# A change to a kernel

A Trainium2 kernel in raw Bass. Each change is traced through the code before it is run; then its result is given, and at the end why.

## The inputs

From the reference program:

~~~python
D_MODEL = 1024
BATCH = 1
SEQ = 512
DEPTH = 2
N_MIXERS = 2
EPS = 1e-6
POOL_WINDOWS = (2, 4, 8, 16)
N_POOL_GROUPS = len(POOL_WINDOWS)
POOL_GROUP_DIM = D_MODEL // N_POOL_GROUPS
HEAD_DIM = 64
N_HEADS = D_MODEL // HEAD_DIM
D_ATTN = N_HEADS * HEAD_DIM
ATTN_PATTERNS = ((128, 1), (512, 4), (2048, 16))
N_ATTN_GROUPS = len(ATTN_PATTERNS)
HEAD_GROUPS = tuple(N_HEADS // N_ATTN_GROUPS + (1 if g < N_HEADS % N_ATTN_GROUPS else 0) for g in range(N_ATTN_GROUPS))
ROPE_THETA = 10000.0
D_FF = -(-8 * D_MODEL // (3 * 256)) * 256
N_POOL_LAYERS = (DEPTH + 1) // 2
N_ATTN_LAYERS = DEPTH // 2
NEG_INF = -1e30
MIX_WIDTH = D_MODEL
SGU_CHUNK = 128
SGU_WIDTH = MIX_WIDTH // 2
SGU_GROUPS = 4
SGU_GROUP_DIM = SGU_WIDTH // SGU_GROUPS
ATT_WIDTH = MIX_WIDTH - SGU_WIDTH
ATT_HEAD_DIM = 64
ATT_HEADS = ATT_WIDTH // ATT_HEAD_DIM
IDX_HEADS = 4
IDX_HEAD_DIM = 64
TOPK_MAX = 256
ROPE_THETA_2 = 500000.0
ROPE_FRACTION = 4
D_FF_2 = 2816
Q_BLOCK = 128
RMS_EPS = 1e-6
def setup_inputs(seed=0):
    out = dict(first_inputs(seed))
    for name, value in second_inputs(seed + 1).items():
        if name != "x":
            out[name + "_2"] = value
    return out
def setup_inputs(seed=0):
    import zlib
    import numpy as np
    out = dict(_drawn_inputs(seed))
    spreads = {}
    factors = {'ada_b_2': 3.999,
     'norm_ffn1_2': 8.0,
     'norm_mix_2': 6.584,
     'sgu_b_2': 8.0,
     'norm_ffn2_2': 8.0,
     'final_norm_2': 2.73}
    for name, (base, spread) in spreads.items():
        noise = np.random.default_rng([zlib.crc32(name.encode()), seed]).standard_normal(out[name].shape)
        drawn = base * np.exp(spread * noise) if base else spread * noise
        out[name] = __import__('jax').numpy.asarray(drawn.astype(out[name].dtype))
    for name, factor in factors.items():
        out[name] = (out[name] * factor).astype(out[name].dtype)
    return out
~~~

## The kernel

This version passes the check below. Parts that the changes do not touch are left out, as marked.

~~~python
from contextlib import ExitStack
import numpy as np
import concourse.bass as bass
from concourse import mybir
P = 128
S = 512
D = 1024
KC = D // P
NB = S // P
DFF = 2816
NF = DFF // P
HD = 64
EPS = 1e-6
NEG = -1e30
TAKEN = -3e38
SLAB = 1024
RAW = 4
SPL = 2
F32 = mybir.dt.float32
FR = mybir.dt.float32r
# ... lines 21 to 25 left out
HEAD_GROUPS = ((0, 6), (6, 11), (11, 16))
TOPK = 128
SGU_GROUPS = 4
IDX_HEADS = 4
N_MOD = 9
# ... lines 31 to 38 left out
TRI = [64 * b * (b + 1) for b in range(NB + 1)]
PT_BLOCKS = 3 * (NB - 1) + NB
def constants():
    ident = np.eye(P, dtype=np.float32)
# ... lines 43 to 60 left out
    masks = np.zeros((4, P, TRI[NB]), np.float32)
    for n, rule in enumerate(rules):
        bias = np.where(rule, 0.0, NEG).astype(np.float32)
# ... lines 64 to 81 left out
        step = 2.0 ** (e - bits + 1)
# ... lines 83 to 87 left out
def program(nc, x, norm_mix, norm_ffn, norm_final, pool_w_in, pool_w_group, pool_scale, pool_w_out,
# ... lines 89 to 91 left out
    with ExitStack() as ctx:
# ... lines 93 to 95 left out
        def place(name, shape, dt=F32, at=None):
            size = int(np.prod(shape[1:])) * 4
            if at is None:
                at = cursor[0]
                cursor[0] += (size + 31) // 32 * 32
                assert cursor[0] <= arena_at + 212480, (name, cursor[0] - arena_at)
            return nc.alloc_sbuf_tensor_at(name, shape, dt, offset=at)
        xT = place("xT", [P, KC, S])
        h_hi = place("h_hi", [P, KC, S], FR)
        h_lo = place("h_lo", [P, KC, S], FR)
# ... lines 106 to 120 left out
        work = place("work", [P, 4, S])
        vec = place("vec", [P, N_VEC])
        adab = place("adab", [P, 2 * N_MOD * KC])
        mod = place("mod", [P, 2 * N_MOD * KC])
# ... lines 125 to 130 left out
        reg = cursor[0]
        REG_END = reg + 2 * NF * S * 4
        assert REG_END <= arena_at + 212480, REG_END - arena_at
        ident, upper = squares[:, 0, :], squares[:, 3, :]
# ... lines 135 to 151 left out
        BF = mybir.dt.bfloat16
        side = {"st_hi": place("st_hi", [P, 2, S], FR, at=ada_at), "st_lo": place("st_lo", [P, 2, S], FR, at=ada_at + 2 * S * 4),
# ... lines 154 to 158 left out
                "PTl0": place("probsT_lo0", [P, PT_BLOCKS * P], FR, at=ada_at + 2 * S * 4 + 2 * PT_BLOCKS * P * 4)}
        assert 2 * S * 4 + 3 * PT_BLOCKS * P * 4 <= 12 * S * 4
# ... lines 161 to 182 stand in the diff
        def sem(name):
            return ctx.enter_context(nc.semaphore(name))
# ... lines 185 to 190 left out
        s_lo = sem("slab_lo_ready")
        s_used = sem("slab_used_by_pe")
        s_x = sem("x_chunk_ready")
# ... lines 194 to 200 left out
        s_hhi = sem("h_hi_ready")
        s_hlo = sem("h_lo_ready")
        s_actT = sem("tile_out_by_act")
# ... lines 204 to 225 left out
        s_postmm = sem("post_mm_done")
        s_post = sem("post_done")
        s_iw = sem("index_weights_mm")
        s_wi = sem("index_weights_ready")
# ... lines 230 to 233 left out
        s_wT = sem("sgu_w_ready")
        s_idxmm = sem("index_scores_mm")
        s_relu = sem("index_relu_ready")
        s_idx = sem("index_score_added")
        s_mask = sem("topk_mask_ready")
        s_sgumm = sem("sgu_mm_done")
        s_sgu = sem("sgu_out_ready")
        s_scmm = sem("scores_mm")
        s_masked = sem("scores_masked")
        s_exp = sem("exp_done")
        s_tr = sem("probs_transposed")
        s_pth = sem("probsT_hi_ready")
        s_pt = sem("probsT_ready")
        s_vh = sem("v_hi_ready")
        s_vl = sem("v_lo_ready")
        s_sel = sem("head_selection_ready")
        s_ch = sem("coef_hi_ready")
        s_cl = sem("coef_lo_ready")
        s_pv = sem("pv_done")
        s_o = sem("o_out")
        s_aw = sem("alpha_exponent_ready")
        s_ae = sem("alpha_exp_done")
        s_on = sem("o_scaled")
        s_otr = sem("coef_spread")
# ... lines 258 to 263 stand in the diff
            v = kview(w)
            return [v[:, 4 * half:4 * half + 4, col0 + 256 * j:col0 + 256 * j + 256]
                    for j in range(n_pairs) for half in range(2)]
# ... lines 267 to 269 left out
        ROTATED = ("q", "k", "iq", "ik")
        A1_GROUPS = [(2, [(kind, 2 * j), (kind, 2 * j + 1)]) for kind in ("q", "k", "v") for j in range(4)]
        A2_GROUPS = [(2, [("iq", 0), ("iq", 1)]), (1, [("ik", 0)])]
        for kind in ("q", "k", "v", "va", "u"):
# ... lines 274 to 276 left out
        N0 = {}
# ... lines 278 to 287 left out
        H0 = {name: 8 * i for i, name in enumerate(
            ["n0", "n1", "n2", "attn0", "n3", "n5", "n6", "attn1", "n7", "n8", "n9", "attn2", "n10"])}
        HT0 = {name: 8 * i for i, name in enumerate(["n0", "n1", "n2", "n3", "n5", "n6", "n7", "n8", "n9", "n10"])}
        LATE = {1: "ffn0", 2: "proj0", 3: "ffn1", 4: "ffn2", 6: "proj1", 7: "ffn3", 8: "ffn4", 9: "proj2", 10: "ffn5"}
        OT0 = [0, 9, 14]
        OUT_BANK = {"pool_out": 4, "out0": 0, "out1": 0, "out2": 0}
        SCORE_BANKS = (0, 1, 6)
        V0 = [0, 8, 12]
        ACT0 = {"pool": 0} | {f: 8 + NF * f for f in range(6)}
        ATT = [dict(nh=16, u0=0, h0=0, b=a1), dict(nh=8, u0=64, h0=16, b=a2), dict(nh=8, u0=96, h0=24, b=a2)]
        for t in ATT:
            t["nu"] = 4 * t["nh"]
        AT0, DT0, a, d = {}, {}, 0, 0
        for name in N0:
# ... lines 302 to 304 left out
            elif name.startswith("ffn"):
                a += NF
# ... lines 307 to 312 stand in the diff
        @block.sync
        def _(sp):
# ... lines 315 to 321 left out
            def load_list(name, srcs, c):
                for j, src in enumerate(srcs):
                    load(N0[name] + j, src, shape=c)
# ... lines 325 to 342 left out
            for layer in range(2):
# ... lines 344 to 355 left out
                sp.dma_start(dst[:, :, HD + IDX_HEADS:P], ikw[:, :, IDX_HEADS:HD]).then_inc(s_ik2, 16)
                rest = []
                for off in (OFF_Q, OFF_K, OFF_V, OFF_VA, OFF_U):
# ... lines 359 to 365 stand in the diff
                sp.dma_start(out[0, b * P:(b + 1) * P, :], y_nat[:, b, :]).then_inc(s_out[b], 16)
# ... lines 367 to 414 left out
        def _(act):
            steps = [0]
            def link(ins):
                steps[0] += 1
                ins.then_inc(s_act, 1)
                act.wait_ge(s_act, steps[0])
# ... lines 421 to 459 left out
            def residual_squares(q, ks):
                for k in ks:
                    square_chunk(q, k)
# ... lines 463 to 486 left out
            def out_phase(name, q_next):
                nb = N0[name]
                for j in range(4):
                    split_hi(nb + 2 * j + 2)
# ... lines 491 to 496 stand in the diff
                rotated = 0
                def relus(x0):
                    for x in (x0, x0 + 1):
                        y, n = 12 * (m - 1) + x, (x // 4 + 2) * P
                        act.wait_ge(s_idxmm, y + 1)
                        if x >= 2:
                            act.wait_ge(s_idx, y - 1)
                        nc.scalar.activation(work[:, x % 2, 0:n], bank[6 + x % 2][:, 0:n], ACT.Relu).then_inc(s_relu, 1)
                turning = []
                for g, (slabs, tiles) in enumerate(groups + [(0, [])]):
                    if m and g == 3:
                        act.wait_ge(s_iw, m)
# ... lines 509 to 519 stand in the diff
                            nc.scalar.activation(bufs["ikTh"][0:HD, 0, :], bufs["rot"][0:HD, rotated % 2, :], ACT.Copy)\
                                .then_inc(s_roth, 1)
                        else:
# ... lines 523 to 529 stand in the diff
                        if kind == "u":
                            nc.scalar.activation(bufs["uT"][:, idx, :], src, ACT.Gelu).then_inc(s_actT, 1)
# ... lines 532 to 534 left out
                        if kind in ROTATED:
                            if kind == "ik":
                                rows = slice(HD, HD + IDX_HEADS)
                                nc.scalar.activation(bufs["score"][rows, 0:S], src[rows, :], ACT.Copy).then_inc(s_iwT, 1)
                            nc.scalar.activation(bufs["st_hi"][:, staged % 2, :], src, ACT.Copy).then_inc(s_actT, 1)
                        else:
# ... lines 541 to 546 stand in the diff
                v_per_unit = nh // 8
                act.wait_ge(s_post, PO0[m] + (24 if m == 0 else 19))
                def probs_hi(u):
                    h, b = u // 4, u % 4
                    act.wait_ge(s_tr, u0 + u + 1)
                    if b == 0 and h >= 2:
                        act.wait_ge(s_pv, t["h0"] + h - 1)
                    dst = b_["PTh"][:, h % 2, :].rearrange("p (n q) -> p n q", q=P)[:, b:b + 3 * b + 1:3, :]
                    nc.scalar.activation(dst, bank[2 + u % 2][:, 0:(b + 1) * P].rearrange("p (n q) -> p n q", q=P), ACT.Copy)\
                        .then_inc(s_pth, 1)
                def o_out(h):
                    act.wait_ge(s_pv, t["h0"] + h + 1)
                    rows = slice(HD * (h % 2), HD * (h % 2) + HD)
                    nc.scalar.activation(b_["oT"][rows, h // 2, :], bank[4 + h % 2][0:HD, :], ACT.Copy).then_inc(s_o, 1)
                for u in range(nu):
# ... lines 562 to 570 left out
                    nc.scalar.activation(b_["P"][:, u % 2, 0:n], bank[SCORE_BANKS[u % 3]][:, 0:n], ACT.Exp, scale=-1.0,
                                         bias=b_["nmx"][:, u:u + 1], accum_out=b_["den"][:, u:u + 1]).then_inc(s_exp, 1)
                    if u:
# ... lines 574 to 587 stand in the diff
                for n in range(nh // 2):
                    act.wait_ge(s_on, OT0[m] + n + 2)
# ... lines 590 to 645 left out
            for l in range(2):
# ... lines 647 to 655 stand in the diff
                    norm_tail(8, "n8", 72)
            norm_tail(11, None, None)
        @block.vector
        def _(dve):
            steps = [0]
            V = nc.vector
            def link(ins):
                steps[0] += 1
                ins.then_inc(s_dve, 1)
                dve.wait_ge(s_dve, steps[0])
            def split_lo(nb, i=0):
                if nb >= n_slabs:
                    return
                dve.wait_ge(s_hi, nb + 1 + 4 * i)
                V.tensor_tensor(w_lo[:, nb % SPL, :], raw[:, nb % RAW, :], w_hi[:, nb % SPL, :].bitcast(F32),
                                ALU.subtract).then_inc(s_lo, 1)
            def add_square(q, k):
                if k == 0:
                    return
                dve.wait_ge(s_sq, 8 * q + k + 1)
                if k > 1:
                    dve.wait_ge(s_sum, 7 * q + k - 1)
                V.tensor_tensor(sumsq[:], sumsq[:], sq[:, (7 * q + k - 1) % 2, :], ALU.add).then_inc(s_sum, 1)
# ... lines 679 to 712 left out
            def residual(c, src, gate):
                V.scalar_tensor_tensor(out=xT[:, c, :], in0=src, scalar=1.0 if gate is None else gate[:, c:c + 1],
                                       in1=xT[:, c, :], op0=ALU.mult, op1=ALU.add).then_inc(s_x, 1)
            def ffn(f, q_next, gate):
                nb, at, dt, aa = N0[f"ffn{f}"], AT0[f"ffn{f}"], DT0[f"ffn{f}"], ACT0[f]
                def ada_half(i, half):
                    dve.wait_ge(s_adaload[half], 16 * (N_MOD * f + 1) + 16 * i)
                    for j in range(4):
# ... lines 721 to 726 left out
                        else:
                            ins = V.scalar_tensor_tensor(out=ada_acc[:], in0=w, scalar=cact[:, k:k + 1], in1=ada_acc[:],
# ... lines 729 to 830 left out
            def project(m, groups, bufs):
# ... lines 832 to 835 left out
                def posts(tiles):
                    for kind, idx in tiles:
# ... lines 838 to 843 stand in the diff
                            V.tensor_copy(dst, aux[:].rearrange("p (b d) -> p b d", d=P)).then_inc(s_post, 1)
# ... lines 845 to 861 left out
                def take_rotated(g, tiles, first):
                    for c, (kind, idx) in enumerate(tiles):
# ... lines 864 to 873 left out
                        if i >= 2:
# ... lines 875 to 884 stand in the diff
                        w = bufs["score"][:, TRI[b]:TRI[b + 1]]
                        dve.wait_ge(s_relu, y + 1)
# ... lines 887 to 891 left out
                        V.scalar_tensor_tensor(out=w, in0=work[:, x % 2, 0:(b + 1) * P], scalar=bufs["wi"][:, b, h:h + 1],
                                               in1=bufs["causal"][:, TRI[b]:TRI[b + 1]] if h == 0 else w,
# ... lines 894 to 906 stand in the diff
                    posts([t for t in pending if t[0] != "u"])
# ... lines 908 to 912 left out
                        V.tensor_tensor(bufs["wT"][:], bank[7][:].rearrange("p (g t) -> p g t", t=P),
                                        upper.unsqueeze(1).to_broadcast([P, 4, P]), ALU.mult).then_inc(s_wT, 1)
# ... lines 915 to 917 left out
                        V.tensor_scalar(bufs["masks"][:, 0, TRI[b]:TRI[b + 1]], bufs["score"][:, TRI[b]:TRI[b + 1]],
                                        -2e38, NEG, ALU.is_gt, ALU.mult).then_inc(s_mask, 1)
# ... lines 920 to 932 left out
            def sgu(m, bufs, g):
                dve.wait_ge(s_sgumm, 4 * (m - 1) + g + 1)
                dve.wait_ge(s_actT, AT0[f"proj{m}"] + 20 + g)
# ... lines 936 to 954 stand in the diff
                                           in1=bufs["masks"][:, g, TRI[b]:TRI[b + 1]], scale=-(HD ** -0.5), scalar=3e38,
                                           op0=ALU.add, op1=ALU.min, accum_out=bufs["nmx"][:, u:u + 1]).then_inc(s_masked, 1)
                def probs_lo(u):
                    h, b = u // 4, u % 4
                    dve.wait_ge(s_pth, u0 + u + 1)
                    hi = bufs["PTh"][:, h % 2, :].rearrange("p (n q) -> p n q", q=P)[:, b:b + 3 * b + 1:3, :]
                    lo = bufs[f"PTl{h % 2}"][:].rearrange("p (n q) -> p n q", q=P)[:, b:b + 3 * b + 1:3, :]
                    V.tensor_tensor(lo, bank[2 + u % 2][:, 0:(b + 1) * P].rearrange("p (n q) -> p n q", q=P),
                                    hi.bitcast(F32), ALU.subtract).then_inc(s_pt, 1)
# ... lines 964 to 966 left out
                for u in range(nu):
# ... lines 968 to 974 stand in the diff
                    if u == 4:
                        dve.wait_ge(s_vl, V0[m] + nh // 2)
                    if u + 3 < nu:
# ... lines 978 to 990 stand in the diff
                F = bufs["fine"]
                if m == 0:
# ... lines 993 to 1005 left out
                    for g, (lo, hi) in enumerate(HEAD_GROUPS):
                        last = V.tensor_tensor(F[:, 5, :, lo:hi], F[:, 5, :, lo:hi],
# ... lines 1008 to 1012 left out
                V.tensor_tensor(bufs["cTl"][0:nh, :], bank[6][0:nh, :], bufs["cTh"][0:nh, :].bitcast(F32), ALU.subtract).then_inc(s_cl, 1)
# ... lines 1014 to 1020 left out
                        V.tensor_tensor(work[:, n % 2, :], bufs["oT"][:, n, :], bank[7 - n % 2][:], ALU.mult).then_inc(s_on, 1)
# ... lines 1022 to 1091 left out
            for l in range(2):
# ... lines 1093 to 1101 stand in the diff
                    norm_tail(8, "n8", coefs[:, 1, 0, :], 72)
# ... lines 1103 to 1109 left out
        def _(pe):
            T = nc.tensor
            def mm3(dst, wh, wl, mh, ml, first, last):
                T.matmul(dst, wh, mh, start=first, stop=False)
                T.matmul(dst, wh, ml, start=False, stop=False)
                return T.matmul(dst, wl, mh, start=False, stop=last)
            def slab(nb, c):
                return (w_hi[:, nb % SPL, :].rearrange("p (k c) -> p k c", c=c),
                        w_lo[:, nb % SPL, :].rearrange("p (k c) -> p k c", c=c))
# ... lines 1119 to 1217 left out
            def project(m, groups, bufs, hname):
# ... lines 1219 to 1251 left out
                            bufs["ikTh"][r, 0, k], bufs["ikTl"][r, 0, k], True, True).then_inc(s_idxmm, 1)
# ... lines 1253 to 1264 stand in the diff
                    if slabs == 2:
# ... lines 1266 to 1271 stand in the diff
                        pe.wait_ge(s_lo, n + 1)
# ... lines 1273 to 1290 left out
                    tiles_done += len(tiles)
# ... lines 1292 to 1304 stand in the diff
                n_post = 24 if m == 0 else 19
                pe.wait_ge(s_post, PO0[m] + n_post)
                pe.wait_ge(s_actT, AT0[f"out{m}"])
                def scores(u):
                    h, b = u // 4, u % 4
                    if u >= 3:
                        pe.wait_ge(s_exp, u0 + u - 2)
                    r = slice(HD * (h % 2), HD * (h % 2) + HD)
                    q, k = slice(b * P, (b + 1) * P), slice(0, (b + 1) * P)
                    mm3(bank[SCORE_BANKS[u % 3]][:, k], bufs["qTh"][r, h // 2, q], bufs["qTl"][r, h // 2, q],
                        bufs["kTh"][r, h // 2, k], bufs["kTl"][r, h // 2, k], True, True).then_inc(s_scmm, 1)
                def values(h):
# ... lines 1317 to 1321 left out
                    for k in range(NB):
                        v = slice(k * P + HD * (h % 2), k * P + HD * (h % 2) + HD)
                        cc, pt = c + (4 if m else 0), slice(4 * k * P, 4 * k * P + (NB - k) * P)
                        ins = mm3(bank[4 + h % 2][0:HD, k * P:S], h_hi[:, cc, v], h_lo[:, cc, v],
                                  bufs["PTh"][:, h % 2, pt], bufs[f"PTl{h % 2}"][:, pt], k == 0, k == NB - 1)
# ... lines 1327 to 1338 stand in the diff
                        pe.wait_ge(s_pt, u0 + u - 1)
# ... lines 1340 to 1342 left out
                    if u + 3 < nu:
                        scores(u + 3)
# ... lines 1345 to 1352 stand in the diff
                ins.then_inc(s_otr, 1)
                pe.wait_ge(s_sel, m + 1)
# ... lines 1355 to 1412 left out
            for l in range(2):
# ... lines 1414 to 1423 stand in the diff
# ... lines 1424 to 1454 left out
~~~

## The check

Each version is built for the chip and then run in the instruction-level simulator with its race detector on. The run must end, and the outputs must be finite and agree with the reference within bounds. A version can fail by a data race, a semaphore race, a deadlock, NaN or inf, wrong values, a read of memory that it has not written, or a refusal by the build. The simulator fills memory that was never written with NaN and refuses most reads of bytes that still belong to an earlier tile.

## Change 1, to the kernel above

~~~diff
--- before.py
+++ after.py
@@ -161,22 +161,27 @@
         sel = place("sel", [P, 16, HD], FR, at=work_at + 2 * S * 4)
         def head_layout(prefix, n, more):
             got = layout(prefix, [("qTh", [P, n, S], FR), ("qTl", [P, n, S], FR), ("kTh", [P, n, S], FR),
-                                  ("kTl", [P, n, S], FR), ("vN", [P, NB, n * P], F32)] + more)
+                                  ("kTl", [P, n, S], FR)] + more)
             got["oT"] = place(prefix + "oT", [P, n, S], at=reg)
             got["fine"] = place(prefix + "fine", [P, 6, NB, 16], at=reg + 2 * n * S * 4)
             got["cTh"] = place(prefix + "cTh", [P, S], FR, at=reg + 3 * n * S * 4)
             got["cTl"] = place(prefix + "cTl", [P, S], FR, at=reg + (3 * n + 1) * S * 4)
-            got["PTl1"] = place(prefix + "probsT_lo1", [P, PT_BLOCKS * P], FR,
-                                at=reg + 4 * n * S * 4 + (0 if n == 8 else 4 * S * 4))
             return got | side
-        a1 = head_layout("a1_", 8, [("masks", [P, 3, TRI[NB]], BF), ("nmx", [P, 64], F32), ("den", [P, 64], F32)])
+        a1 = head_layout("a1_", 8, [("vN", [P, NB, 8 * P], F32), ("masks", [P, 3, TRI[NB]], BF), ("nmx", [P, 64], F32),
+                                    ("den", [P, 64], F32)])
+        a1["PTl1"] = place("a1_probsT_lo1", [P, PT_BLOCKS * P], FR, at=reg + 32 * S * 4)
+        SCORE_AT = reg + (16 + 4 + 6 + 4 + 4) * S * 4
         a2 = head_layout("a2_", 4, [
+            ("vNh", [P, NB, 4 * P], FR),
             ("iqTh", [P, 2, S], FR), ("iqTl", [P, 2, S], FR), ("ikTh", [P, 1, S], FR), ("ikTl", [P, 1, S], FR),
             ("uT", [P, 4, S], F32), ("vaN", [P, NB, 512], F32),
             ("score", [P, TRI[NB]], F32), ("causal", [P, TRI[NB]], BF), ("masks", [P, 1, TRI[NB]], BF),
             ("sguw", [P, 4, P], F32), ("wT", [P, 4, P], F32), ("bbc", [P, 4, P], F32),
             ("nmx", [P, 32], F32), ("den", [P, 32], F32), ("wi", [P, NB, 4], F32),
             ("m8", [P, 3, 8], F32)])
+        a2["vNl"] = place("a2_vNl", [P, NB, 4 * P], FR, at=reg + 20 * S * 4)
+        a2["PTl1"] = place("a2_probsT_lo1", [P, PT_BLOCKS * P], FR, at=SCORE_AT)
+        assert PT_BLOCKS * P * 4 <= TRI[NB] * 6
         yT = place("yT", [P, KC, S], at=reg)
         y_nat = place("y_nat", [P, NB, D], at=reg + KC * S * 4)
         bank = [ctx.enter_context(nc.psum_tensor(f"bank{i}", [P, S], F32)) for i in range(8)]
@@ -258,6 +263,8 @@
         s_ytr = sem("y_transposed")
         s_ynat = sem("y_natural_ready")
         s_out = [sem(f"out_block{b}_stored") for b in range(NB)]
+        s_even = sem("even_chunk_of_a_slab_done")
+        s_part = sem("first_part_added_to_x")
         def kview(w):
             return w.rearrange("(k p) c -> p k c", p=P)
         def pairs_of(w, col0, n_pairs):
@@ -307,6 +314,7 @@
                 d += NF
             elif name.startswith("proj"):
                 a += sum(len(t) for _, t in (A1_GROUPS if name == "proj0" else A2_GROUPS))
+        FILL = {u: ("u", 2 * u) for u in range(8)} | {u: ("out", 2 * (u - 16)) for u in range(16, 32)}
         PO0 = [0, 24, 24 + 19]
         RO0 = [0, 16, 16 + 11]
         block = ctx.enter_context(nc.Block())
@@ -359,7 +367,8 @@
                     rest += pairs_of(w, off, 2)
                 for j, src in enumerate(rest):
                     load(nb + 3 + j, src, shape=256)
-                load_list(f"out{1 + layer}", pairs_of(mix_w_out_2[layer], 0, 4), 256)
+                by_pair = pairs_of(mix_w_out_2[layer], 0, 4)
+                load_list(f"out{1 + layer}", by_pair[0::2] + by_pair[1::2], 256)
                 load_ffn(3 + 2 * layer)
             for b in range(NB):
                 sp.wait_ge(s_ynat, 2 * b + 2)
@@ -491,6 +500,13 @@
                     if j < 3:
                         split_hi(nb + 2 * j + 3)
                     residual_squares(q_next, (2 * j, 2 * j + 1))
+            def out_rest(name, q_next):
+                nb = N0[name]
+                split_hi(nb + 5)
+                for j in range(4):
+                    if j < 3:
+                        split_hi(nb + 6 + j)
+                    residual_squares(q_next, (2 * j, 2 * j + 1))
             def project(m, groups, bufs):
                 nb, at = N0[f"proj{m}"], AT0[f"proj{m}"]
                 n, tile, staged = nb, 0, 0
@@ -509,11 +525,17 @@
                         nc.scalar.activation(bufs["wi"][:].rearrange("p b h -> p (b h)"), bank[6][:, 0:16], ACT.Copy)\
                             .then_inc(s_wi, 1)
                     for j in range(slabs):
-                        if m and 4 <= g <= 6:
-                            relus(4 * (g - 4) + 2 * j)
+                        if m and 7 <= 2 * g + j <= 12:
+                            relus(2 * (2 * g + j - 7))
                         split_hi(n + 2 + j)
                     n += slabs
                     for kind, idx in turning:
+                        if kind == "v":
+                            aux = bank[4 + (staged - len(turning) + turning.index((kind, idx))) % 2]
+                            act.wait_ge(s_postmm, PO0[m] + staged - len(turning) + turning.index((kind, idx)) + 1)
+                            nc.scalar.activation(bufs["vNh"][:, :, idx * P:(idx + 1) * P], aux[:].rearrange("p (b d) -> p b d", d=P),
+                                                 ACT.Copy).then_inc(s_vh, 1)
+                            continue
                         act.wait_ge(s_rot, RO0[m] + rotated + 1)
                         if kind == "ik":
                             nc.scalar.activation(bufs["ikTh"][HD:P, 0, :], bufs["rot"][0:HD, rotated % 2, :], ACT.Copy)
@@ -523,7 +545,7 @@
                             nc.scalar.activation(bufs[kind + "Th"][:, idx, :], bufs["rot"][:, rotated % 2, :], ACT.Copy)\
                                 .then_inc(s_roth, 1)
                         rotated += 1
-                    turning = [t for t in tiles if t[0] in ROTATED]
+                    turning = [t for t in tiles if t[0] in ROTATED or (m and t[0] == "v")]
                     for kind, idx in tiles:
                         act.wait_ge(s_used, n)
                         src = bank[2 * (g % 2) + idx % 2][:]
@@ -541,6 +563,54 @@
                             nc.scalar.activation(bufs["st_v"][:, staged % 2, :], src,
                                                  ACT.Gelu if kind == "va" else ACT.Copy).then_inc(s_actT, 1)
                         staged += 1
+            def mix(m):
+                t = ATT[m]
+                u0, h0, b_, nu, nh = t["u0"], t["h0"], a2, t["nu"], t["nh"]
+                nb, out = N0[f"proj{m}"] + 21, N0[f"out{m}"]
+                act.wait_ge(s_post, PO0[m] + 19)
+                def probs_hi(u):
+                    h, b = u // 4, u % 4
+                    act.wait_ge(s_tr, u0 + u + 1)
+                    if b == 0 and h >= 2:
+                        act.wait_ge(s_pv, h0 + h - 1)
+                    dst = b_["PTh"][:, h % 2, :].rearrange("p (n q) -> p n q", q=P)[:, b:b + 3 * b + 1:3, :]
+                    nc.scalar.activation(dst, bank[2 + u % 2][:, 0:(b + 1) * P].rearrange("p (n q) -> p n q", q=P), ACT.Copy)\
+                        .then_inc(s_pth, 1)
+                def o_out(h):
+                    act.wait_ge(s_pv, h0 + h + 1)
+                    rows = slice(HD * (h % 2), HD * (h % 2) + HD)
+                    nc.scalar.activation(b_["oT"][rows, h // 2, :], bank[4][0:HD, :], ACT.Copy).then_inc(s_o, 1)
+                for u in range(nu):
+                    n = (u % 4 + 1) * P
+                    act.wait_ge(s_masked, u0 + u + 1)
+                    if u >= 2:
+                        act.wait_ge(s_tr, u0 + u - 1)
+                    nc.scalar.activation(b_["P"][:, u % 2, 0:n], bank[SCORE_BANKS[u % 3]][:, 0:n], ACT.Exp, scale=-1.0,
+                                         bias=b_["nmx"][:, u:u + 1], accum_out=b_["den"][:, u:u + 1]).then_inc(s_exp, 1)
+                    if u:
+                        probs_hi(u - 1)
+                    if u % 4 == 2 and u >= 4:
+                        o_out(u // 4 - 1)
+                    if u == 4:
+                        split_hi(out)
+                    if u == 8:
+                        split_hi(out + 1)
+                        for idx in (2, 3):
+                            act.wait_ge(s_used, nb + 2)
+                            nc.scalar.activation(b_["uT"][:, idx, :], bank[3 + 2 * (idx - 1)][:], ACT.Gelu).then_inc(s_actT, 1)
+                    if 10 <= u < 14:
+                        g = u - 10
+                        act.wait_ge(s_sgu, 4 * (m - 1) + g + 1)
+                        nc.scalar.activation(h_hi[:, g, :], work[:, 2 + g % 2, :], ACT.Copy).then_inc(s_hhi, 1)
+                    if u in (20, 24, 28):
+                        split_hi(out + (u - 20) // 4 + 2)
+                probs_hi(nu - 1)
+                o_out(nh - 1)
+                act.wait_ge(s_otr, OT0[m] + 1)
+                nc.scalar.activation(b_["cTh"][0:nh, :], bank[6][0:nh, :], ACT.Copy).then_inc(s_ch, 1)
+                for n in range(nh // 2):
+                    act.wait_ge(s_on, OT0[m] + n + 2)
+                    nc.scalar.activation(h_hi[:, 4 + n, :], work[:, n % 2, :], ACT.Copy).then_inc(s_hhi, 1)
             def attention(m):
                 t = ATT[m]
                 u0, b_, nu, nh = t["u0"], t["b"], t["nu"], t["nh"]
@@ -574,14 +644,9 @@
                         probs_hi(u - 1)
                     if u % 4 == 2 and u >= 4:
                         o_out(u // 4 - 1)
-                    if m and u % 4 == 2 and u // 4 < SGU_GROUPS:
-                        g = u // 4
-                        act.wait_ge(s_sgu, 4 * (m - 1) + g + 1)
-                        nc.scalar.activation(h_hi[:, g, :], work[:, 2 + g % 2, :], ACT.Copy).then_inc(s_hhi, 1)
                 probs_hi(nu - 1)
-                if m == 0:
-                    act.wait_ge(s_aw, 1)
-                    nc.scalar.activation(a1["fine"][:, 1], a1["fine"][:, 0], ACT.Exp).then_inc(s_ae, 1)
+                act.wait_ge(s_aw, 1)
+                nc.scalar.activation(a1["fine"][:, 1], a1["fine"][:, 0], ACT.Exp).then_inc(s_ae, 1)
                 o_out(nh - 1)
                 act.wait_ge(s_otr, OT0[m] + 1)
                 nc.scalar.activation(b_["cTh"][0:nh, :], bank[6][0:nh, :], ACT.Copy).then_inc(s_ch, 1)
@@ -647,9 +712,9 @@
                 q = 5 + 3 * l
                 ffn(2 + 2 * l, q + 1)
                 norm_tail(q + 1, ["n6", "n9"][l], 72 * l + 24)
-                project(1 + l, A2_GROUPS, a2)
-                attention(1 + l)
-                out_phase(f"out{1 + l}", q + 2)
+                project(1 + l, A2_GROUPS[:-1], a2)
+                mix(1 + l)
+                out_rest(f"out{1 + l}", q + 2)
                 norm_tail(q + 2, ["n7", "n10"][l], 72 * l + 48)
                 ffn(3 + 2 * l, q + 3)
                 if l == 0:
@@ -838,6 +903,12 @@
                         j = post[0]
                         post[0] += 1
                         aux = bank[4 + j % 2]
+                        if m and kind == "v":
+                            dve.wait_ge(s_vh, V0[m] + idx + 1)
+                            v = slice(idx * P, (idx + 1) * P)
+                            V.tensor_tensor(bufs["vNl"][:, :, v], aux[:].rearrange("p (b d) -> p b d", d=P),
+                                            bufs["vNh"][:, :, v].bitcast(F32), ALU.subtract).then_inc(s_post, 1)
+                            continue
                         if kind in ("v", "va"):
                             dve.wait_ge(s_postmm, PO0[m] + j + 1)
                             dst = bufs["vN" if kind == "v" else "vaN"][:, :, idx * P:(idx + 1) * P]
@@ -875,10 +946,9 @@
                             dve.wait_ge(s_post, PO0[m] + i - 1)
                         V.tensor_tensor(bufs["rot"][:, i % 2, :], src, bufs["cos"][:, 0, :], ALU.mult).then_inc(s_dveT2, 1)
                 staged, taken, rotated, first = [0], [0], [0], 0
-                two = [((2, 3), 2)]
-                ROUNDS = {5: ([((1,), 1)], [((1,), 1)]), 6: ([((1,), 2)], [((1,), 3)]),
-                          7: ([((1,), 4)], [((1, 2, 3), 1), ((1,), 4)]),
-                          8: (two, two), 9: (two, two), 10: (two, two), 11: (two, [((2, 3), 1)])}
+                ROUNDS = {12: [((1,), 2)], 13: [((1,), 2)], 14: [((1, 2, 3), 1)], 15: [((1, 2, 3), 1)],
+                          16: [((1, 2, 3), 2)], 17: [((1, 2, 3), 2)], 18: [((1, 2, 3), 2)], 19: [((1, 2, 3), 2)],
+                          20: [((1, 2, 3), 2)], 21: [((2, 3), 4)]}
                 def index_sums(x0):
                     for x in (x0, x0 + 1):
                         y, b, h = 12 * (m - 1) + x, x // 4 + 1, x % 4
@@ -894,13 +964,14 @@
                                                op0=ALU.mult, op1=ALU.add).then_inc(s_idx, 1)
                 for g, (slabs, tiles) in enumerate(groups):
                     for j in range(slabs):
-                        if m and 4 <= g <= 6:
-                            index_sums(4 * (g - 4) + 2 * j)
+                        slot = 2 * g + j
+                        if m and 7 <= slot <= 12:
+                            index_sums(2 * (slot - 7))
                         split_lo(n + 2 + j)
-                        if m and g >= 5:
-                            if g <= 7 and j == 0:
-                                dve.wait_ge(s_idx, 12 * (m - 1) + 4 * (g - 4))
-                            for blocks, rounds in ROUNDS[g][j]:
+                        if m and slot == 12:
+                            dve.wait_ge(s_idx, 12 * m)
+                        if m and slot >= 12:
+                            for blocks, rounds in ROUNDS[slot]:
                                 for _ in range(rounds):
                                     topk_round(bufs, blocks)
                     n += slabs
@@ -936,19 +1007,101 @@
                 dst = work[:, 2 + g % 2, :]
                 if g >= 2:
                     dve.wait_ge(s_hlo, H0[f"attn{m}"] + g - 1)
-                link(V.tensor_tensor(dst.rearrange("p (n t) -> p n t", t=P), bank[7][:].rearrange("p (n t) -> p n t", t=P),
+                mixed = bank[5 + 2 * (g % 2)]
+                link(V.tensor_tensor(dst.rearrange("p (n t) -> p n t", t=P), mixed[:].rearrange("p (n t) -> p n t", t=P),
                                      bufs["bbc"][:, g:g + 1, :].to_broadcast([P, NB, P]), ALU.add))
                 V.tensor_tensor(dst, dst, bufs["uT"][:, g, :], ALU.mult).then_inc(s_sgu, 1)
             def sgu_lo(m, g):
                 dve.wait_ge(s_hhi, H0[f"attn{m}"] + g + 1)
                 V.tensor_tensor(h_lo[:, g, :], work[:, 2 + g % 2, :], h_hi[:, g, :].bitcast(F32), ALU.subtract).then_inc(s_hlo, 1)
+            def mix(m, gate):
+                t = ATT[m]
+                u0, bufs, nu, nh = t["u0"], a2, t["nu"], t["nh"]
+                nb, out = N0[f"proj{m}"] + 21, N0[f"out{m}"]
+                def mask_scores(u):
+                    b = u % 4
+                    n = (b + 1) * P
+                    dve.wait_ge(s_scmm, u0 + u + 1)
+                    scores = bank[SCORE_BANKS[u % 3]][:, 0:n]
+                    V.tensor_tensor_reduce(out=scores, in0=scores,
+                                           in1=bufs["masks"][:, 0, TRI[b]:TRI[b + 1]], scale=-(HD ** -0.5), scalar=3e38,
+                                           op0=ALU.add, op1=ALU.min, accum_out=bufs["nmx"][:, u:u + 1]).then_inc(s_masked, 1)
+                def probs_lo(u):
+                    h, b = u // 4, u % 4
+                    dve.wait_ge(s_pth, u0 + u + 1)
+                    hi = bufs["PTh"][:, h % 2, :].rearrange("p (n q) -> p n q", q=P)[:, b:b + 3 * b + 1:3, :]
+                    lo = bufs[f"PTl{h % 2}"][:].rearrange("p (n q) -> p n q", q=P)[:, b:b + 3 * b + 1:3, :]
+                    V.tensor_tensor(lo, bank[2 + u % 2][:, 0:(b + 1) * P].rearrange("p (n q) -> p n q", q=P),
+                                    hi.bitcast(F32), ALU.subtract).then_inc(s_pt, 1)
+                def add_part(c):
+                    if c % 2 == 0:
+                        dve.wait_ge(s_even, 8 * (m - 1) + c // 2 + 1)
+                    else:
+                        dve.wait_ge(s_used, out + c // 2 + 1)
+                    V.scalar_tensor_tensor(out=xT[:, c, :], in0=bank[5 + 2 * (c % 2)][:], scalar=gate[:, c:c + 1],
+                                           in1=xT[:, c, :], op0=ALU.mult, op1=ALU.add).then_inc(s_part, 1)
+                for u in range(3):
+                    mask_scores(u)
+                for u in range(nu):
+                    if u + 3 < nu:
+                        mask_scores(u + 3)
+                    probs_lo(u)
+                    if u == 5:
+                        split_lo(out)
+                    if u == 9:
+                        split_lo(out + 1)
+                    if 9 <= u < 13:
+                        sgu(m, bufs, u - 9)
+                    if 11 <= u < 15:
+                        sgu_lo(m, u - 11)
+                    if u >= 18 and u % 2 == 0:
+                        add_part((u - 18) // 2)
+                    if u in (21, 25, 29):
+                        split_lo(out + (u - 21) // 4 + 2)
+                    if u == nu - 8:
+                        dve.wait_ge(s_hlo, H0[f"attn{m}"] + 4)
+                        V.tensor_copy(sel[0:nh, 0:nh, :], ident[0:nh, 0:nh].unsqueeze(2).to_broadcast([nh, nh, HD])).then_inc(s_sel, 1)
+                add_part(7)
+                den = bufs["den"][:, 0:nu].rearrange("p (h b) -> p b h", b=NB)
+                dve.wait_ge(s_exp, u0 + nu)
+                V.reciprocal(bufs["fine"][:, 5, :, 0:nh], den).then_inc(s_on, 1)
+                dve.wait_ge(s_ch, m + 1)
+                V.tensor_tensor(bufs["cTl"][0:nh, :], bank[6][0:nh, :], bufs["cTh"][0:nh, :].bitcast(F32), ALU.subtract).then_inc(s_cl, 1)
+                dve.wait_ge(s_o, t["h0"] + nh)
+                base = H0[f"attn{m}"]
+                for n in range(nh // 2 + 1):
+                    if n < nh // 2:
+                        dve.wait_ge(s_otr, OT0[m] + n + 2)
+                        if n >= 2:
+                            dve.wait_ge(s_hlo, base + 4 + n - 1)
+                        V.tensor_tensor(work[:, n % 2, :], bufs["oT"][:, n, :], bank[7 - n % 2][:], ALU.mult).then_inc(s_on, 1)
+                    if n:
+                        c = 4 + n - 1
+                        dve.wait_ge(s_hhi, base + c + 1)
+                        V.tensor_tensor(h_lo[:, c, :], work[:, (n - 1) % 2, :], h_hi[:, c, :].bitcast(F32), ALU.subtract)\
+                            .then_inc(s_hlo, 1)
+            def out_rest(name, q_next, gate):
+                nb, e = N0[name], 8 * (int(name[3:]) - 1) + 4
+                split_lo(nb + 5)
+                for j in range(4):
+                    if j < 3:
+                        split_lo(nb + 6 + j)
+                    for c in (2 * j, 2 * j + 1):
+                        if c % 2 == 0:
+                            dve.wait_ge(s_even, e + j + 1)
+                        else:
+                            dve.wait_ge(s_used, nb + 4 + j + 1)
+                        residual(c, bank[c % 4][:], gate)
+                        if c:
+                            add_square(q_next, c - 1)
+                add_square(q_next, 7)
             def attention(m):
                 t = ATT[m]
                 u0, bufs, nu, nh = t["u0"], t["b"], t["nu"], t["nh"]
                 def mask_scores(u):
                     h, b = u // 4, u % 4
                     n = (b + 1) * P
-                    g = [i for i, (lo, hi) in enumerate(HEAD_GROUPS) if lo <= h < hi][0] if m == 0 else 0
+                    g = [i for i, (lo, hi) in enumerate(HEAD_GROUPS) if lo <= h < hi][0]
                     dve.wait_ge(s_scmm, u0 + u + 1)
                     scores = bank[SCORE_BANKS[u % 3]][:, 0:n]
                     V.tensor_tensor_reduce(out=scores, in0=scores,
@@ -968,7 +1121,7 @@
                     if u < 4:
                         for c in range(v_per_unit * u, v_per_unit * (u + 1)):
                             dve.wait_ge(s_vh, V0[m] + c + 1)
-                            cc = c + (4 if m else 0)
+                            cc = c
                             V.tensor_tensor(h_lo[:, cc, :].rearrange("p (b d) -> p b d", d=P), bufs["vN"][:, :, c * P:(c + 1) * P],
                                             h_hi[:, cc, :].bitcast(F32).rearrange("p (b d) -> p b d", d=P), ALU.subtract)\
                                 .then_inc(s_vl, 1)
@@ -978,13 +1131,8 @@
                         mask_scores(u + 3)
                     probs_lo(u)
                     if u == nu - 8:
-                        dve.wait_ge(s_hlo, H0[f"attn{m}"] + (4 if m else 0))
+                        dve.wait_ge(s_hlo, H0[f"attn{m}"])
                         V.tensor_copy(sel[0:nh, 0:nh, :], ident[0:nh, 0:nh].unsqueeze(2).to_broadcast([nh, nh, HD])).then_inc(s_sel, 1)
-                    if m and u // 4 < SGU_GROUPS:
-                        if u % 4 == 0:
-                            sgu(m, bufs, u // 4)
-                        if u % 4 == 2:
-                            sgu_lo(m, u // 4)
                 den = bufs["den"][:, 0:nu].rearrange("p (h b) -> p b h", b=NB)
                 nmx = bufs["nmx"][:, 0:nu].rearrange("p (h b) -> p b h", b=NB)
                 dve.wait_ge(s_exp, u0 + nu)
@@ -1093,9 +1241,9 @@
                 q = 5 + 3 * l
                 ffn(2 + 2 * l, q + 1, coefs[:, l, 3, :])
                 norm_tail(q + 1, ["n6", "n9"][l], coefs[:, l, 1, :], 72 * l + 24)
-                project(1 + l, A2_GROUPS, a2)
-                attention(1 + l)
-                out_phase(f"out{1 + l}", q + 2, mod[:, 72 * l + 40:72 * l + 48])
+                project(1 + l, A2_GROUPS[:-1], a2)
+                mix(1 + l, mod[:, 72 * l + 40:72 * l + 48])
+                out_rest(f"out{1 + l}", q + 2, mod[:, 72 * l + 40:72 * l + 48])
                 norm_tail(q + 2, ["n7", "n10"][l], coefs[:, l, 2, :], 72 * l + 48)
                 ffn(3 + 2 * l, q + 3, coefs[:, l, 4, :])
                 if l == 0:
@@ -1253,12 +1401,9 @@
                 for g, (slabs, tiles) in enumerate(groups):
                     between = None
                     if m and 4 <= g <= 6:
-                        if g == 4:
-                            pe.wait_ge(s_post, PO0[m] + 3)
-                            pe.wait_ge(s_wi, m)
-                            pe.wait_ge(s_wT, m)
-                        index_scores(4 * (g - 4))
-                        between = 4 * (g - 4) + 2
+                        index_scores(2 * (2 * g - 7))
+                    if m and 3 <= g <= 5:
+                        between = 2 * (2 * g - 6)
                     if g >= 2:
                         pe.wait_ge(s_actT, at + counts[g - 2])
                         pe.wait_ge(s_dveT2, RO0[m] + turned[g - 2])
@@ -1266,6 +1411,10 @@
                         for half in range(2):
                             half_pair(n, half, (2 * (g % 2), 2 * (g % 2) + 1), h_hi, h_lo, (s_hlo, H0[hname]) if g == 0 else None)
                             if between is not None and half == 0:
+                                if between == 0:
+                                    pe.wait_ge(s_post, PO0[m] + 3)
+                                    pe.wait_ge(s_wi, m)
+                                    pe.wait_ge(s_wT, m)
                                 index_scores(between)
                     else:
                         hi, lo = slab(n, P)
@@ -1292,13 +1441,122 @@
                     counts.append(tiles_done)
                     turned.append((turned[-1] if turned else 0) + sum(k in ROTATED for k, _ in tiles))
                 posts(pending)
-            def sgu(m, bufs, g):
-                if g:
-                    pe.wait_ge(s_sgu, 4 * (m - 1) + g)
+            def mix(m):
+                t = ATT[m]
+                u0, bufs, nu, nh = t["u0"], a2, t["nu"], t["nh"]
+                nb, out = N0[f"proj{m}"] + 21, N0[f"out{m}"]
+                pe.wait_ge(s_post, PO0[m] + 19)
+                pe.wait_ge(s_actT, AT0[f"out{m}"] - 2)
+                def scores(u):
+                    h, b = u // 4, u % 4
+                    if u >= 3:
+                        pe.wait_ge(s_exp, u0 + u - 2)
+                    r = slice(HD * (h % 2), HD * (h % 2) + HD)
+                    q, k = slice(b * P, (b + 1) * P), slice(0, (b + 1) * P)
+                    mm3(bank[SCORE_BANKS[u % 3]][:, k], bufs["qTh"][r, h // 2, q], bufs["qTl"][r, h // 2, q],
+                        bufs["kTh"][r, h // 2, k], bufs["kTl"][r, h // 2, k], True, True).then_inc(s_scmm, 1)
+                def values(h):
+                    c = h // 2
+                    pe.wait_ge(s_pt, u0 + 4 * h + 4)
+                    if h:
+                        pe.wait_ge(s_o, t["h0"] + h)
+                    for k in range(NB):
+                        v = slice(c * P + HD * (h % 2), c * P + HD * (h % 2) + HD)
+                        pt = slice(4 * k * P, 4 * k * P + (NB - k) * P)
+                        ins = mm3(bank[4][0:HD, k * P:S], bufs["vNh"][:, k, v], bufs["vNl"][:, k, v],
+                                  bufs["PTh"][:, h % 2, pt], bufs[f"PTl{h % 2}"][:, pt], k == 0, k == NB - 1)
+                    ins.then_inc(s_pv, 1)
+                def sgu(g):
+                    pe.wait_ge(s_actT, AT0[f"out{m}"])
+                    if g >= 2:
+                        pe.wait_ge(s_sgu, 4 * (m - 1) + g - 1)
+                    for b in range(NB):
+                        ins = T.matmul(bank[5 + 2 * (g % 2)][:, b * P:(b + 1) * P], bufs["vaN"][:, b, g * P:(g + 1) * P],
+                                       bufs["wT"][:, g, :], start=True, stop=True)
+                    ins.then_inc(s_sgumm, 1)
+                def last_u(step):
+                    n, c, j = nb + step // 8, step // 4 % 2, step % 4
+                    hi, lo = slab(n, 256)
+                    if step % 8 == 0:
+                        pe.wait_ge(s_lo, n + 1)
+                        if step == 0:
+                            pe.wait_ge(s_wT, m)
+                    k = 4 * (step // 8) + j
+                    ins = mm3(bank[5 + 2 * c][:], hi[:, j, c * P:(c + 1) * P], lo[:, j, c * P:(c + 1) * P],
+                              h_hi[:, k, :], h_lo[:, k, :], k == 0, k == KC - 1)
+                    if step % 8 == 7:
+                        ins.then_inc(s_used, 1)
+                def first_part(step):
+                    i, c, j = step // 8, step // 4 % 2, step % 4
+                    n = out + i
+                    hi, lo = slab(n, 256)
+                    if step % 8 == 0:
+                        pe.wait_ge(s_lo, n + 1)
+                    if step == 0:
+                        pe.wait_ge(s_hlo, H0[f"attn{m}"] + 4)
+                        pe.wait_ge(s_sgu, 4 * m)
+                    if i and j == 0:
+                        pe.wait_ge(s_part, 8 * (m - 1) + 2 * i - 1 + c)
+                    ins = mm3(bank[5 + 2 * c][:], hi[:, j, c * P:(c + 1) * P], lo[:, j, c * P:(c + 1) * P],
+                              h_hi[:, j, :], h_lo[:, j, :], j == 0, j == 3)
+                    if step % 8 == 3:
+                        ins.then_inc(s_even, 1)
+                    if step % 8 == 7:
+                        ins.then_inc(s_used, 1)
+                scores(0)
+                scores(1)
+                pe.wait_ge(s_relu, 12 * m)
+                scores(2)
+                for u in range(nu):
+                    if u in FILL:
+                        what, step = FILL[u]
+                        for s in (step, step + 1):
+                            last_u(s) if what == "u" else first_part(s)
+                    pe.wait_ge(s_exp, u0 + u + 1)
+                    if u >= 2:
+                        pe.wait_ge(s_pt, u0 + u - 1)
+                    for k in range(u % 4 + 1):
+                        ins = T.transpose(bank[2 + u % 2][:, k * P:(k + 1) * P], bufs["P"][:, u % 2, k * P:(k + 1) * P], ident)
+                    ins.then_inc(s_tr, 1)
+                    if u + 3 < nu:
+                        scores(u + 3)
+                    if 9 <= u < 13:
+                        sgu(u - 9)
+                    if u % 4 == 1 and u >= 5:
+                        values(u // 4 - 1)
+                values(nh - 1)
+                pe.wait_ge(s_hlo, H0[f"attn{m}"] + 4)
+                pe.wait_ge(s_on, OT0[m] + 1)
                 for b in range(NB):
-                    ins = T.matmul(bank[7][:, b * P:(b + 1) * P], bufs["vaN"][:, b, g * P:(g + 1) * P],
-                                   bufs["wT"][:, g, :], start=True, stop=True)
-                ins.then_inc(s_sgumm, 1)
+                    ins = T.transpose(bank[6][0:nh, b * P:(b + 1) * P], bufs["fine"][:, 5, b, 0:nh], ident)
+                ins.then_inc(s_otr, 1)
+                pe.wait_ge(s_sel, m + 1)
+                pe.wait_ge(s_cl, m + 1)
+                pe.wait_ge(s_part, 8 * m)
+                for n in range(nh // 2):
+                    if n >= 2:
+                        pe.wait_ge(s_on, OT0[m] + n)
+                    pick = sel[0:nh, 2 * n:2 * n + 2, :].rearrange("p h d -> p (h d)")
+                    T.matmul(bank[7 - n % 2][:], pick, bufs["cTh"][0:nh, :], start=True, stop=False)
+                    T.matmul(bank[7 - n % 2][:], pick, bufs["cTl"][0:nh, :], start=False, stop=True).then_inc(s_otr, 1)
+            def out_rest(m):
+                nb, end = N0[f"out{m}"] + 4, ATT[m]["u0"] + ATT[m]["nu"]
+                pe.wait_ge(s_pt, end)
+                pe.wait_ge(s_exp, end)
+                for i in range(4):
+                    if i >= 2:
+                        pe.wait_ge(s_x, free_x[f"out{m}"] + 2 * (i - 1))
+                    hi, lo = slab(nb + i, 256)
+                    pe.wait_ge(s_lo, nb + i + 1)
+                    for c in range(2):
+                        for j in range(4):
+                            if i == 0 and c == 0:
+                                pe.wait_ge(s_hlo, H0[f"attn{m}"] + 4 + j + 1)
+                            ins = mm3(bank[2 * (i % 2) + c][:], hi[:, j, c * P:(c + 1) * P], lo[:, j, c * P:(c + 1) * P],
+                                      h_hi[:, 4 + j, :], h_lo[:, 4 + j, :], j == 0, j == 3)
+                        if c == 0:
+                            ins.then_inc(s_even, 1)
+                    ins.then_inc(s_used, 1)
             def attention(m):
                 t = ATT[m]
                 u0, bufs, nu, nh = t["u0"], t["b"], t["nu"], t["nh"]
@@ -1327,12 +1585,8 @@
                     ins.then_inc(s_pv, 1)
                 scores(0)
                 scores(1)
-                if m:
-                    pe.wait_ge(s_relu, 12 * m)
                 scores(2)
                 for u in range(nu):
-                    if m and u % 4 == 0 and u // 4 < SGU_GROUPS:
-                        sgu(m, bufs, u // 4)
                     b = u % 4
                     pe.wait_ge(s_exp, u0 + u + 1)
                     if u >= 2:
@@ -1345,8 +1599,6 @@
                     if u % 4 == 1 and u >= 5:
                         values(u // 4 - 1)
                 values(nh - 1)
-                if m:
-                    pe.wait_ge(s_hlo, H0[f"attn{m}"] + 4)
                 pe.wait_ge(s_on, OT0[m] + 1)
                 for b in range(NB):
                     ins = T.transpose(bank[6][0:nh, b * P:(b + 1) * P], bufs["fine"][:, 5, b, 0:nh], ident)
@@ -1414,10 +1666,9 @@
                 q = 5 + 3 * l
                 ffn(2 + 2 * l, ["n5", "n8"][l])
                 mean(q + 1)
-                project(1 + l, A2_GROUPS, a2, ["n6", "n9"][l])
-                attention(1 + l)
-                end = ATT[1 + l]["u0"] + ATT[1 + l]["nu"]
-                out_phase(f"out{1 + l}", h_hi, h_lo, (s_hlo, H0[f"attn{1 + l}"]), [(s_pt, end), (s_exp, end)])
+                project(1 + l, A2_GROUPS[:-1], a2, ["n6", "n9"][l])
+                mix(1 + l)
+                out_rest(1 + l)
                 mean(q + 2)
                 ffn(3 + 2 * l, ["n7", "n10"][l])
                 mean(q + 3)
~~~

### Trace

1. Hunks in order.
- Layout: a1 keeps `vN`, with `PTl1` at reg+32·2048. a2 gets `vNh`, `vNl` at reg+20 units, and `PTl1` over score and causal.
- Two new semaphores, `s_even` and `s_part`.
- `FILL` table.
- SP: out slabs reordered, first halves then second halves.
- ACT: `out_rest`; relus moved to slots 7..12; v split into `vNh` (banks 4/5, `s_vh`); `turning` extended.
- ACT `mix(m)`; `attention` stripped of its m branches; calls changed.
- DVE: v posts write `vNl`; new `ROUNDS`; index sums moved; sgu reads bank 5 or 7; `mix`, `out_rest`; attention stripped; calls.
- PE: index scores moved to g 3..6; `mix` with `last_u`, `first_part`, sgu; `out_rest`; calls.

2. Layout of a2, in units of 2048 bytes: q/k tables 0..16, vNh 16..20, iqTh/iqTl 20..24, ikTh/ikTl 24..26, uT 26..30, vaN 30..34, score at 34. `SCORE_AT` is 16+4+6+4+4 = 34, which matches. PTl1 needs 13·128·4 = 6656 bytes, and score plus causal hold 1280·6 = 7680. It fits, provided `layout` packs bf16 at 2 bytes, and that function is left out.

3. Does `vNl` overwrite iqTh while PE still reads it? The last index scores are x = 10, 11 at PE g=6. ACT `relus(10)` waits on `s_idxmm`, DVE `index_sums(10)` at slot 12 waits on `s_relu`, and the first v post on DVE comes at g=7. The chain orders it.

4. v split, m=1. The A2 tiles are iq, iq, ik, 4 q, 4 k, so v0 is post 11. On ACT `staged - len(turning)` at g=7 is 13-2 = 11, giving bank 4+1 = 5, and DVE uses j=11, the same bank. ACT waits on `s_postmm` PO0+12, and DVE waits on `s_vh` 8+0+1. `V0` = 0, 8, 12 agrees with 8 increments from m=0 and 4 from m=1. DVE increments `s_post` only after ACT's read, so the bank is released after both.

5. Index timing. PE g=3 waits after its first half on `s_post` +3, `s_wi` and `s_wT`. ACT issues `s_wi` at g=3 before its slabs. Where PE raises `s_iw` and at which g DVE writes `wT` are left out; nothing can be concluded there.

6. Top-k rounds. Block 1: slots 12 and 13 give 4, 14 and 15 give 2, 16..20 give 10, so 16. Blocks 2 and 3: 2+10+4 = 16. Both equal 128/8.

7. Slabs of the last u group. Groups hold 2+1+2·(g-2) slabs before g, so g=11 starts at 21, matching `N0 + 21`. Project's g=10 splits slabs 21 and 22. `last_u` runs steps 0..15 over u=0..7: step 0 is bank 5 k=0, step 4 bank 7 k=0, step 8 bank 5 k=4, step 15 bank 7 k=7 with `s_used`. Bank 7 was released by `s_relu` 12m and `s_wT`. ACT at u=8 applies Gelu from bank[3+2·1]=5 and bank[3+2·2]=7, reaching `s_actT` +23 = AT0[out], which PE's `sgu` waits for at u=9. These agree.

8. SGU inside `mix`. PE issues sgu(0) at u=9, sgu(1) at 10, sgu(2) at 11, sgu(3) at 12. For g≥2 PE waits on `s_sgu` 4(m-1)+g-1; sgu(2) needs DVE's sgu(0), issued by DVE at u=9. ACT at u=10 waits on `s_sgu` +1, writes `h_hi[:, 0]` and raises `s_hhi` to base+1. That side progresses.

9. DVE side of the same loop. The lines run in this order in each u:
`if 9 <= u < 13: sgu(m, bufs, u - 9)`
`if 11 <= u < 15: sgu_lo(m, u - 11)`
- u=9: sgu(0), no `s_hlo` wait.
- u=10: sgu(1), no `s_hlo` wait.
- u=11: sgu(2) first, then sgu_lo(0).
Inside `sgu` the retained lines are `if g >= 2: dve.wait_ge(s_hlo, H0[f"attn{m}"] + g - 1)`. With g=2 this is base+1. Who supplies that increment?

10. `H0["attn1"]` is entry 7 of the list, so base = 56. Before it come n0, n1, n2, attn0, n3, n5 and n6, eight increments each, exactly 56. Is there a surplus? The v parts of m=0 increment `s_vl`, not `s_hlo`, and the new v posts increment `s_post`. The printed increments of `s_hlo` in the mix are `sgu_lo` and the final o chunks, both on DVE. So count 57 comes only from sgu_lo(0), which stands behind sgu(2) on the same DVE stream. DVE waits for 57 while its next instructions would produce it. The old attention had sgu_lo(0) at u=2 and sgu(2) at u=8, so the wait was already met there; the new spacing of two iterations, with sgu placed first, reverses it.

11. Could reordering rescue it? The wait stands in DVE's instruction stream, and the Trainium skill (PSUM page) gives VectorE a strict FIFO queue. Nothing behind the wait issues. The other engines then stop: DVE never issues mask_scores(15), so ACT and PE run dry a few units later.

12. The remaining places. `first_part` waits on `s_part` 8(m-1)+2i-1+c: i=1,c=0 needs 1, and add_part(0) at DVE u=18 follows PE step 3 at u=17; i=3,c=1 at u=30 needs 6, and add_part(5) comes at DVE u=28. `s_even` gets 4+4 per layer, matching `e = 8(m-1)+4`. The slab order `by_pair[0::2]` gives the k 0..3 halves for `h_hi[:, j]`. Splits at u=20, 24, 28 wait on slabs used at PE u=19, 23, 27. All consistent, but reached only after u=11.

13. Weighing. The self-wait of step 10 is met on every schedule, at the first mix, u=11. Nothing printed before it shows a race or a build refusal; the left-out lines of step 5 could only hang it sooner. The forecast is a hang: DVE waits for `s_hlo` 57, whose increment lies behind the wait in its own stream.

Verdict before the run: it deadlocks (chance of passing: 3 in 100).

### Result

The version deadlocked.

~~~text
DeadlockException: Deadlock detected!
simulate(): machine quiescent with 12 timeline(s) still parked — deadlock:
  Core 0: DVE waits for an instruction of its own.
  The program has branches, so an instruction said to be still to come may never run.
  Core 0: DVE is stuck at I-6278 (TensorTensor, kernel.py:1011): h_lo_ready (Sem123) is 56 and must be >= 57. DVE I-6282 (TensorTensor, kernel.py:1016) would add 1, but comes 2 instructions after this wait, on the same engine; 47 more instructions would add to it.
  Core 0: PE is stuck at I-13624 (EventSemaphore, just before kernel.py:1519): exp_done (Sem165) is 77 and must be >= 78. ACT I-2673 (Activation, kernel.py:588) would add 1, but comes 2 instructions after I-2670, where ACT is stuck; 50 more instructions would add to it.
  Core 0: SP is stuck at I-542 (DMACopy, kernel.py:327): slab_lo_ready (Sem112) is 273 and 
~~~

## Trying a fix

Step 9 found the order and step 10 the fault: DVE's `sgu(2)` needs `h_lo_ready` 57, it stands at 56, and `sgu_lo(0)` follows two instructions later. PE's `exp_done` 78 trails behind it. The SP entry is cut off. Issuing `sgu_lo` first supplies the count.

~~~diff
--- before.py
+++ after.py
@@ -1051,8 +1051,8 @@
                     if u == 9:
                         split_lo(out + 1)
+                    if 11 <= u < 15:
+                        sgu_lo(m, u - 11)
                     if 9 <= u < 13:
                         sgu(m, bufs, u - 9)
-                    if 11 <= u < 15:
-                        sgu_lo(m, u - 11)
                     if u >= 18 and u % 2 == 0:
                         add_part((u - 18) // 2)
~~~

At u=11 `sgu_lo(0)` needs only ACT's `s_hhi` from u=10, then `sgu(2)` finds 57; u=12 repeats this for 58. No count changes, and `work` is still rewritten only after its low part is taken. The remaining risk is untested: `first_part`, `out_rest`, the second layer and its left-out loads. The printed counts for `s_part`, `s_even` and `s_used` agree there, so a pass is likely. Chance of passing: 82 in 100.

The patched version passed the check.

The run confirms that DVE gets through `mix` in both layers and that the left-out parts raise no fault in the simulator; the patched version was not run on a chip. The swap cures the fault: it adds no wait and removes none. It gives up nothing of the change, since `sgu(2)` and `sgu(3)` needed the earlier low parts in any order. The forecast's remaining risks did not show.

## Why change 1 failed

A wait can be met only by instructions ahead of it in its own stream or by another engine. The Trainium skill's PSUM page calls VectorE's queue strict FIFO, so a chip would hang too (not run). Before the change `attention` ran `sgu_lo(0)` at u=2 and `sgu(2)` at u=8. Deleting the wait would be no cure in the failing order: it guards the rewriting of `work[:, 2 + g % 2, :]`, and without it `sgu(2)` would overwrite that slot before `sgu_lo(0)` had read it.

The trace in hindsight. The forecast of a hang was right, by the right cause. Steps 9 and 10 decided it and hold.

Step 11 is wrong in how the others stop: "DVE never issues mask_scores(15), so ACT and PE run dry". DVE does not issue it, but scores up to 14 were already masked, and the exp that PE lacks is that of u=13. ACT likely stopped earlier, at u=12, on the third `s_sgu` of the layer, which `sgu(2)` would have given.

Steps 2 and 5 left the packing and `wT` open because of left-out lines. The first result settles that the build accepted the kernel and that `project(1)` ran through. The patched version passed, so neither raised a fault in the simulator, and the counts of step 12 were reached and met.

To carry over. When a change respaces or reorders helpers on one engine, count for each wait the increments that stand before it in that engine's stream and those that other engines can still give. If the missing one comes only from a later instruction of the same engine, the wait never ends. The trip in which the two helpers first fire together is the place to look first, but the later trips need the same count.
